# A change to a kernel

A Trainium2 kernel in raw Bass. Each change is traced through the code before it is run; then its result is given, and at the end why.

## The inputs

From the reference program:

~~~python
D_MODEL = 2048
BATCH = 1
SEQ = 256
DEPTH = 1
EPS = 1e-6
SSD_WIDTH = D_MODEL // 2
SSD_HEAD_DIM = 64
SSD_HEADS = SSD_WIDTH // SSD_HEAD_DIM
SSD_GROUPS = 2
SSD_STATE = 128
SSD_CONV = 4
SSD_CHUNK = 128
ATT_WIDTH = D_MODEL - SSD_WIDTH
ATT_HEAD_DIM = 128
ATT_HEADS = ATT_WIDTH // ATT_HEAD_DIM
ATT_KV_HEADS = 4
IDX_HEADS = 16
IDX_HEAD_DIM = 64
IDX_TOPK_MAX = 256
Q_BLOCK = 128
D_FF = 4 * D_MODEL
MIX_WIDTH = SSD_WIDTH + ATT_WIDTH
DT_COL_SCALE = 0.1
N_Z = SSD_WIDTH
N_BC = SSD_GROUPS * SSD_STATE
CONV_CH = SSD_WIDTH + 2 * N_BC
N_DT = SSD_HEADS
N_Q = ATT_HEADS * ATT_HEAD_DIM
N_KV = ATT_KV_HEADS * ATT_HEAD_DIM
N_QI = IDX_HEADS * IDX_HEAD_DIM
N_KI = IDX_HEAD_DIM
N_WI = IDX_HEADS
IN_SIZES = (N_Z, CONV_CH, N_DT, N_Q, N_KV, N_KV, N_QI, N_KI, N_WI)
IN_WIDTH = N_Z + CONV_CH + N_DT + N_Q + 2 * N_KV + N_QI + N_KI + N_WI
N_MIXERS = 4
FOX_HEADS = 16
FOX_HEAD_DIM = D_MODEL // FOX_HEADS
LRU_WIDTH = 2688
LRU_BLOCKS = 16
CONV_WIDTH = 4
LRU_C = 8.0
def setup_inputs(seed=0):
    out = dict(first_inputs(seed))
    for name, value in second_inputs(seed + 1).items():
        if name != "x":
            out[name + "_2"] = value
    return out
def setup_inputs(seed=0):
    import zlib
    import numpy as np
    out = dict(_drawn_inputs(seed))
    spreads = {}
    factors = {'conv_b': 6.945,
     'g_ssd': 12.521,
     'g_q': 8.0,
     'g_k': 8.0,
     'g_kidx': 4.6,
     'g_mlp': 3.274,
     'fox_b_f_2': 24.48,
     'norm_g_2': 8.0}
    for name, (base, spread) in spreads.items():
        noise = np.random.default_rng([zlib.crc32(name.encode()), seed]).standard_normal(out[name].shape)
        drawn = base * np.exp(spread * noise) if base else spread * noise
        out[name] = __import__('jax').numpy.asarray(drawn.astype(out[name].dtype))
    for name, factor in factors.items():
        out[name] = (out[name] * factor).astype(out[name].dtype)
    return out
~~~

## The kernel

This version passes the check below. Parts that the changes do not touch are left out, as marked.

~~~python
from contextlib import ExitStack
import concourse.bass as bass
from concourse import mybir
P = 128
TOK = 256
NT = TOK // P
D = 2048
KT = D // P
EPS = 1e-6
NEG = -1e30
SSD_W, HEADS_S, HD_S, GROUPS, STATE, TAPS = 1024, 16, 64, 2, 128, 4
HPG = HEADS_S // GROUPS
# ... lines 13 to 27 left out
HEADS_F = 16
F = 4 * D
HALF = F // 2
UP = HALF // 512
DOWN = D // 512
HT = HALF // P
# ... lines 34 to 38 left out
SLOTS = HALF // (2 * P)
UNITS = (3, 5, 6, 8, 9, 11, 12)
SUMMED = 2 * len(UNITS)
# ... lines 42 to 52 left out
def hybrid_then_fox(nc, x, g_mix, w_in, conv_w, conv_b, dt_bias, a_log, d_skip, g_ssd, g_q, g_k,
# ... lines 54 to 56 left out
    with ctx:
        def sem(name):
            return ctx.enter_context(nc.semaphore(name))
# ... lines 60 to 87 left out
        def combinations(start, at, which):
            end = start
            for i in which:
                end = summed_blocks(end, at, i)
            return end
        FEW, MORE = range(2), range(2, len(UNITS))
# ... lines 94 to 123 left out
                    [("Z", [P, NT, SSD_W], F32)])
        at = region(at, [("QI", [P, HEADS_I // 2, TOK], F32), ("R", [P, 2, 512], F32)],
                    [("QT", [P, HEADS_A, TOK], F32), ("KTt", [P, KV_A, TOK], F32)])
        at = region(at, [("KI2", [P, NT, 2 * HD_I], F32), ("KIT", [P, TOK], F32), ("SC", [P, 3 * P], F32),
                         ("WK", [P, TOK], F32), ("GT", [P, TOK], F32), ("EQ", [P, TOK], F32),
                         ("CS", [P, TOK], F32), ("M8", [P, 8], F32)],
                    [("Lm", [P, 4, 3 * P], F32), ("V", [P, NT, KV_A * HD], F32)])
        assert combinations(arena, "b", MORE) <= arena + 4 * NT * D
        at = region(arena, [("HB", [P, NT, D], F32)], [("FQ", [P, HEADS_F, TOK], F32)])
        low = region(at, [("hh", [P, HT, TOK], F32R), ("hl", [P, HT, TOK], F32R), ("RB", [P, 2, 512], F32)])
        combinations(low, "g", FEW)
        region(at, [("hh_hl", [P, 2 * HT, TOK], F32)])
        region(at, [("G1", [P, D], F32)])
        at = region(at, [("FK", [P, HEADS_F, TOK], F32)])
        region(at, [("NPf", [P, KT, 2 * HEADS_F], F32R), ("NRf", [P, KT, HEADS_F], F32)])
        low = region(at, [("FV", [P, NT, D], F32), ("PTf", [P, HEADS_F, 3 * P], F32)])
        region(low, [("Lf", [P, 2, 3 * P], F32),
                    ("FS", [P, 10, NT * HEADS_F], F32), ("FB", [P, HEADS_F], F32),
                    ("CT", [HEADS_F, TOK], F32),
                    ("BT", [P, 8, 3 * P], F32), ("Uf", [P, P], F32), ("ONE", [P, P], F32),
                    ("FST", [P, 16], F32), ("RCf", [P, TOK], F32)],
               [("FTT", [2 * HEADS_F, TOK], F32)])
        SM, VB, PR, PC, SQS, DTS, FMm, Um, Vm, MK = (T[n] for n in "SM VB PR PC SQS DTS FMm Um Vm MK".split())
        CB, BM, Y, XD, E, GS, XC, PTm, XDD, ST = (T[n] for n in "CB BM Y XD E GS XC PTm XDD ST".split())
        GR = T["GR"]
        U, Q, K, Z, QI, R, QT, KTt, KI2, KIT = (T[n] for n in "U Q K Z QI R QT KTt KI2 KIT".split())
        SC, WK, GT, EQ, CS, M8, Lm, V = (T[n] for n in "SC WK GT EQ CS M8 Lm V".split())
        HB, FQ, hh, hl, RB, FK, G1, FV, PTf = (T[n] for n in "HB FQ hh hl RB FK G1 FV PTf".split())
        Lf, FS, FB, CT, BT, Uf, ONE = (T[n] for n in "Lf FS FB CT BT Uf ONE".split())
        kept_x = nc.dram_tensor("kept_x", (TOK, D), F32).ap().rearrange("(t p) n -> p t n", p=P)
        kept_turned = nc.dram_tensor("kept_turned", (P, 2 * len(SPILLED), 2, TOK), F32).ap()
        sums = nc.dram_tensor("key_sums", (HEADS_F, TOK), F32).ap()
        FST, G = T["FST"], T["G"]
        narrow = {0: (T["NHm"], T["NRm"], T["NLm"]), 2: (T["NPf"][:, :, 0:HEADS_F], T["NRf"], T["NPf"][:, :, HEADS_F:])}
        NPf = T["NPf"]
        SMT, FTT = T["SMT"], T["FTT"]
        RCm, RCf = T["RCm"], T["RCf"]
        bank = [ctx.enter_context(nc.psum_tensor(f"bank{i}", [P, 512], F32)) for i in range(8)]
        acc = [[bank[0], bank[1]], [bank[2], bank[3]]]
        side = bank[4:8]
        raw_landed = [sem(f"raw_landed{i}") for i in range(4)]
# ... lines 165 to 170 stand in the diff
        x_landed = [sem(f"x_landed{i}") for i in range(8)]
        g_landed = sem("g_landed")
        narrow_landed = sem("narrow_landed")
        narrow_high = sem("narrow_high")
        narrow_low = sem("narrow_low")
        g1_landed = sem("g1_landed")
        vec_landed = sem("vec_landed")
        gs_landed = sem("gs_landed")
        fb_landed = sem("fb_landed")
        sums_stored = sem("sums_stored")
        bias_landed = sem("bias_landed")
        bias_ready = sem("bias_ready")
        x_kept = sem("x_kept")
        x_back = sem("x_back")
        turned_kept = sem("turned_kept")
        turned_back = [sem(f"turned_back{i}") for i in range(2)]
        comb_part = sem("comb_part")
        comb_sums = sem("comb_sums")
        comb_high = sem("comb_high")
        comb_low = sem("comb_low")
        mixed_right = sem("mixed_right")
        mixed_part = sem("mixed_part")
        mixed_sums = sem("mixed_sums")
        mixed_high = sem("mixed_high")
        mixed_low = sem("mixed_low")
        pair_part = sem("pair_part")
        pair_side = sem("pair_side")
        pair_early = sem("pair_early")
        consts_ready = sem("consts_ready")
        pool_order = sem("pool_order")
        dve_order = sem("dve_order")
        act_order = sem("act_order")
        sum_ready = sem("sum_ready")
        ssq_ready = sem("ssq_ready")
        var_ready = sem("var_ready")
        std_ready = sem("std_ready")
        gmix_landed = sem("gmix_landed")
        gains_ready = sem("gains_ready")
        piece_landed = [sem(f"piece_landed{k}") for k in range(KT)]
        piece_high = sem("piece_high")
        opening_low = sem("opening_low")
# ... lines 212 to 252 left out
        B_HALF = UP + 2 * DOWN
        def up_acc(half, n):
            return 2 * n - (1 if half == 0 and n else 0)
        O_DOWN = [up_acc(half, UP) for half in range(2)]
# ... lines 257 to 265 left out
        wide_chunks = ({B_FOX + n for n, (kind, _) in enumerate(FOX) if n and kind in TFORM}
                       | {b0 + half * B_HALF + n for b0 in (B_M1, B_M2) for half in range(2) for n in range(UP)}
                       - narrow_chunks)
        PHASES = {b: (1, 1) for b in narrow_chunks}
        PHASES.update((b, (3, 0)) for b in wide_chunks)
        for b0 in (B_M1, B_M2):
            for half in range(2):
                first = b0 + half * B_HALF + (half == 0)
                lead, rest = ((3, 2), (3, 0)) if half else ((1, 3), (1, 0))
                PHASES.update((b, rest) for b in wide_chunks if first <= b < first + UP)
                PHASES[first, 0] = lead
# ... lines 277 to 328 left out
        def summed_unit(m, half, i):
            return SUMMED * (m // 3) + half * len(UNITS) + i
        def mixed_unit(m, half, c, i):
            return MIXED * (m // 3) + (2 * half + c) * len(UNITS) + i
# ... lines 333 to 336 left out
        def combos(m, i):
            at = "g" if i in FEW else "bx"[m // 3]
            cs, ch, cl = (T[f"{n}{at}{i}"] for n in ("CS", "CH", "CL"))
            tile = 2 * UNITS[i]
# ... lines 341 to 345 left out
        def left(tile, k):
            return P if k == 0 and tile // 2 in UNITS else TOK
        def after_slot(b, s):
            return 4 * b + s + 1
# ... lines 350 to 370 left out
            ins.then_inc(side_free[uses[name][0]], 1)
        def bc(ap, n):
            return ap.unsqueeze(2).broadcast_to([P, ap.shape[1], n])
        def heads(ap, n):
            return ap.rearrange("p (h d) -> p h d", d=n)
        def ctr(k):
            return (slice(0, P), slice(P, 3 * P))[k]
        @block.sync
        def _(sp):
            def chunk(w, b, j, k0, col):
                if not (isinstance(b, int) and b == 0):
                    sp.wait_ge(chunk_used, 4 * b + j - 3)
                src = w[k0 * P:(k0 + 4) * P, col].rearrange("(k p) n -> p k n", p=P)
                sp.dma_start(slot(raw, b, j), src).then_inc(raw_landed[j], 16)
            def panel(w, b, k0, col):
                for j in range(4):
                    chunk(w, b, j, k0 + 4 * j, slice(col, col + 512))
            def turned_part(i):
                k0, k1 = SPILLED[i]
                return XHL[:, k0:k1, :, :].bitcast(F32), kept_turned[:, 2 * i:2 * i + 2, :, :]
            def turned_store(i):
                here, there = turned_part(i)
                sp.dma_start(there, here).then_inc(turned_kept, 16)
            def turned_load(m, i):
                if i == 0:
                    sp.wait_ge(turned_kept, 96 * (m // 3 + 1))
                here, there = turned_part(i)
                sp.dma_start(here, there).then_inc(turned_back[i // 3], 16)
            def half_panels(w, b, col, kept={}, after={}):
                for j in range(4):
                    sp.wait_ge(chunk_used, 4 * b + j - 3)
                    c, r = col + 256 * (j // 2), 8 * P * (j % 2)
                    sp.dma_start(slot(raw, b, j).rearrange("p a (c n) -> p (a c) n", n=256),
                                 w[r:r + 8 * P, c:c + 256].rearrange("(k p) n -> p k n", p=P))\
                      .then_inc(raw_landed[j], 16)
                    if j in kept:
                        at = (slice(0, P), kept[j] // 2, slice(1024 * (kept[j] % 2), 1024 * (kept[j] % 2) + 1024))
                        sp.wait_ge(sum_ready, 12)
                        sp.dma_start(kept_x[at], X[at]).then_inc(x_kept, 16)
                    if j in after:
                        after[j]()
            def narrow_weights(w, dst, col, width, n0):
                sp.dma_start(dst[:, :, n0:n0 + width], w[:, col:col + width].rearrange("(k p) n -> p k n", p=P))\
                  .then_inc(narrow_landed, 16)
            def mlp(w_a, w_b, b0, last_gain=None):
                m = 3 if last_gain is not None else 1
                for half in range(2):
                    b = b0 + half * B_HALF
                    if half == 0:
                        panel(w_a, b, 0, half * HALF)
                    else:
                        half_panels(w_a, b, half * HALF, after={0: lambda: [turned_load(m, q) for q in range(3, 6)]})
                    for n in range(1, UP):
                        kept = {1: {1: 0, 3: 1}, 2: {1: 2, 3: 3}} if half == 0 and last_gain is not None else {}
                        half_panels(w_a, b + n, half * HALF + 512 * n, kept.get(n, {}))
                        if half == 0 and n >= 2:
                            turned_store(n - 2)
                    for c in range(2):
                        for i in range(SLOTS):
                            bi, j = b + UP + 4 * c + i // 4, i % 4
                            sp.wait_ge(chunk_used, 4 * bi + j - 3)
                            r = half * HALF + 2 * P * i
                            sp.dma_start(slot(raw, bi, j).rearrange("p (k c) n -> p k (c n)", k=2),
                                         w_b[r:r + 2 * P, PAIR * c:PAIR * c + PAIR].rearrange("(k p) n -> p k n", p=P))\
                              .then_inc(raw_landed[j], 16)
                            if half == 0 and c and i == 15:
                                for q in range(3):
                                    turned_load(m, q)
                            if half and c and last_gain is not None and i == 1:
# ... lines 440 to 446 stand in the diff
            def x_part(i, c0, width):
                cols = slice(c0, c0 + width)
                sp.dma_start(X[:, :, cols], x[0].rearrange("(t p) n -> p t n", p=P)[:, :, cols])\
                  .then_inc(x_landed[i], 16)
            x_part(0, 0, 256)
            for k in range(KT):
                sp.dma_start(slot(raw, B_WIN, k // 4)[:, k % 4, :], w_in[0][k * P:(k + 1) * P, C_QI:C_QI + 512])\
                  .then_inc(piece_landed[k], 16)
                if k % 2 == 0 and k < KT - 2:
                    x_part(k // 2 + 1, 128 * k + 256, 256)
            for n in range(1, len(WIN)):
                for j in range(4):
                    chunk(w_in[0], B_WIN + n, j, 4 * j, slice(WIN[n][1], WIN[n][1] + 512))
                    if n == 1 and j == 2:
                        narrow_weights(w_in[0], narrow[0][1], C_KI, W_KW, 0)
                        narrow_weights(w_in[0], narrow[0][1], C_DT, HEADS_S, W_KW)
            for n in range(DOWN):
                panel(w_out[0], B_WOUT + n, 0, 512 * n)
            mlp(w_up[0], w_down[0], B_M1)
            for n, (kind, col) in enumerate(FOX):
                if kind in TFORM and n:
                    half_panels(fox_w_in[0], B_FOX + n, col)
                else:
                    panel(fox_w_in[0], B_FOX + n, 0, col)
                if n == 0:
                    narrow_weights(fox_w_in[0], narrow[2][1], 3 * D, HEADS_F, 0)
            for n in range(DOWN):
                panel(fox_w_out[0], B_FOUT + n, 0, 512 * n)
                if n == 0:
                    sp.dma_start(G1[:, :], norm_g[0, 1].unsqueeze(0).broadcast_to([P, D])).then_inc(g1_landed, 16)
            mlp(mlp_w1[0], mlp_w2[0], B_M2, norm_g[0, 3])
            for t in range(NT):
                for q in range(4):
                    cols = slice(512 * q, 512 * q + 512)
                    sp.wait_ge(x_final, 4 * t + q + 1)
                    sp.dma_start(out[0, t * P:(t + 1) * P, cols], X[:, t, cols]).then_inc(out_stored, 16)
            sp.wait_ge(out_stored, 128)
        def landed(b, j):
            return 16 * b
        def split(b, j):
            return 4 * b + j - 3
        @block.gpsimd
        def _(pool):
            def causal(t):
                pool.memset(t[:, :], 0.0).then_inc(pool_order, 1)
            def causal_select(t):
                for c in (0, 2 * P):
                    last = pool.affine_select(out=t[:, c:c + P], in_=t[:, c:c + P], compare_op=ALU.is_ge,
                                              fill=NEG, base=0, pattern=[[-1, P]], channel_multiplier=1)
                return last
# ... lines 497 to 520 left out
            pool.wait_ge(chunk_used, 4 * B_FOX)
# ... lines 522 to 547 left out
        def _(act):
# ... lines 549 to 559 left out
            def take_quarter(m, q):
                if m == 1:
                    act.wait_ge(chunk_used, 4 * (B_WOUT + DOWN - 1) + q + 1)
# ... lines 563 to 590 left out
            def square_sums(which, q, src):
                act.wait_ge(ssq_ready, 4 * which + q + 1)
                after(act.activation(junk[:, :], src[0], ACT.Square, accum_out=ssq[:, 0, q:q + 1]))
                act.activation(junk[:, :], src[1], ACT.Square, accum_out=ssq[:, 1, q:q + 1]).then_inc(ssq_ready, 1)
            def squares(which, q):
                if which == 2:
                    act.wait_ge(chunk_used, 4 * (B_FOUT + q) + 4)
                    square_sums(which, q, [acc[(O_FOUT + q) % 2][t][:, :] for t in range(NT)])
                else:
                    act.wait_ge(sum_ready, 4 * (which - which // 3) + q + 1)
                    src = HB if which == 4 else X
                    square_sums(which, q, [src[:, t, 512 * q:512 * q + 512] for t in range(NT)])
# ... lines 603 to 612 left out
            def take(kind, o, n, b):
                if kind in ("xbc", "fq", "fk"):
                    return
                act.wait_ge(chunk_used, 4 * b + 4)
# ... lines 617 to 634 left out
            def mlp(b0, o0, u0, which):
                m = 3 if which == 4 else 1
                def pair_slot(b, half, c, s):
                    if s in UNITS:
                        i = UNITS.index(s)
                        n = mixed_unit(m, half, c, i)
# ... lines 641 to 646 left out
                def whole(u, o, b):
                    act.wait_ge(chunk_used, 4 * b + 4)
# ... lines 649 to 651 left out
                def part(u, o, b, j):
                    act.wait_ge(chunk_used, 4 * b + j + 1)
# ... lines 654 to 664 left out
                def hidden(j, half, n, b):
                    if j >= 2:
                        if half == 0 and n == 0:
                            return
                        u, e, wide, tile = up_acc(half, n), 1, False, 4 * n
                    else:
                        n, b = n - 1, b - 1
                        if n < 0:
                            return
                        u, e, wide, tile = up_acc(half, n + 1) - 1, 3, half == 0 and n == 0, 4 * n + 2
                        if wide:
                            tile = 4 * n
                    o, u = o0 + half * O_HALF + u, u0 + half * U_HALF[0] + u
                    if j % 2:
                        high(u, half, tile, wide)
                        if tile // 2 - 1 in UNITS:
                            i = UNITS.index(tile // 2 - 1)
                            act.wait_ge(comb_sums, summed_unit(m, half, i) + 1)
                            for cs, ch, _ in combos(m, i):
                                ins = act.activation(ch, cs, ACT.Copy)
                            ins.then_inc(comb_high, 1)
                    elif wide:
                        whole(u, o, b)
                    else:
                        part(u, o, b, e)
                for half in range(2):
                    b = b0 + half * B_HALF
                    if half:
                        act.wait_ge(pair_part, parts(m, 0, 1) + 5)
                    for n in range(UP):
                        for j in range(4):
                            if n or j >= (2 if half else 3 if which == 1 else 4):
                                hi(b + n, j)
                            if which == 4 and half == 0 and (n, j) in ((1, 2), (2, 0), (2, 2), (3, 0)):
                                squares(3, (2 * n + j // 2) - 3)
                            hidden(j, half, n, b + n)
                    od = o0 + half * O_HALF + O_DOWN[half]
                    for c in range(2):
                        bp = b + UP + 4 * c
                        for s in range(SLOTS):
                            pair_slot(bp, half, c, s)
# ... lines 706 to 712 stand in the diff
                                    act.activation(RB[:, 0, :], acc[od % 2][0][:, :], ACT.Copy)\
                                       .then_inc(acc_freed[od % 2][0], 1)
                            if half and c and s in (2, 4):
                                squares(which, s // 2 - 1)
                            if half and c and which == 1 and s == 15:
                                take_quarter(2, 0)
                                take_quarter(2, 1)
                    if half == 0:
                        hi(b + UP + 8, 0)
                        hi(b + UP + 8, 1)
            def piece(k):
                act.wait_ge(piece_landed[k], 16)
                h, w = (slot(z, B_WIN, k // 4)[:, k % 4, :] for z in (wh, raw))
                act.activation(h, w, ACT.Copy).then_inc(piece_high, 1)
            def first_squares(q):
                act.wait_ge(x_landed[2 * q], 16)
                act.wait_ge(x_landed[2 * q + 1], 16)
                for t in range(NT):
                    ins = act.activation(junk[:, :], X[:, t, 512 * q:512 * q + 512], ACT.Square,
                                         accum_out=ssq[:, t, q:q + 1])
                    if t < NT - 1 or q < 3:
                        after(ins)
                if q == 3:
                    ins.then_inc(ssq_ready, 1)
            act.dma_start(GR[:, :], g_mix[0].rearrange("(k p) -> k p", p=P)).then_inc(gmix_landed, 16)
            wait_full(act, "gmix")
            free(act.activation(gT[:, 0:KT], side_bank("gmix")[:, 0:KT], ACT.Copy), "gmix")
            wait_emptied(act, "gmix")
            for n in range(8):
                if n == 0:
                    piece(0)
                take_pair(0, n)
                if n:
                    piece(2 * n)
                piece(2 * n + 1)
                if n in (2, 4):
                    first_squares(n // 2 - 1)
            hi(B_WIN + 1, 0)
            first_squares(2)
            first_squares(3)
            def dt_logs(T, asked, told):
# ... lines 754 to 882 left out
            def fox_part(n, j):
                acc_o = fox_acc(n) + j // 2
                act.wait_ge(chunk_used, 4 * (B_FOX + n) + j + 1)
# ... lines 886 to 919 left out
            def fox_high(n):
                act.wait_ge(chunk_used, 4 * (B_FOUT - 1) + n // 2 + 1)
# ... lines 922 to 987 left out
            for t in range(NT):
                if t == 0:
                    act.wait_ge(norm_tokens, 1)
                else:
                    act.wait_ge(chunk_used, 4 * (B_FOUT + DOWN))
# ... lines 993 to 1018 left out
        def _(dve):
# ... lines 1020 to 1101 left out
            def add_panel(o, b, q, dst, scale=None, first=False):
                dve.wait_ge(chunk_used, 4 * b + 4)
                cols = slice(512 * q, 512 * q + 512)
                for t in range(NT):
                    src = acc[o % 2][t][:, :]
                    if first:
# ... lines 1108 to 1114 left out
            def take(kind, o, n, b):
                dve.wait_ge(chunk_used, 4 * b + 4)
# ... lines 1117 to 1172 left out
            def mlp(b0, o0, u0, dst, m):
# ... lines 1174 to 1198 left out
                def hidden(j, half, n):
# ... lines 1200 to 1207 left out
                        u, wide = up_acc(half, n + 1) - 1, half == 0 and n == 0
                        tile = 4 * n if wide else 4 * n + 2
                    o, u = o0 + half * O_HALF + u, u0 + half * U_HALF[0] + u
                    mixed = tile // 2 - 1 in UNITS
                    if j % 2:
                        low(u, half, tile, wide)
                        if mixed:
                            combos_low(half, UNITS.index(tile // 2 - 1))
                    else:
                        if mixed:
                            i = UNITS.index(tile // 2 - 1)
                            combos_sums(half, i, u - 1)
                            dve.wait_ge(comb_sums, summed_unit(m, half, i) + 1)
                        square(u, o, wide)
                def combos_sums(half, i, u):
                    s0, s1, s2, s3 = (combo(m, i, q)[0] for q in range(4))
                    a11, a21, a12, a22 = (RB[:, k, t * P:(t + 1) * P] for k in range(2) for t in range(2))
                    n = summed_unit(m, half, i)
                    if m == 3 and i >= 2:
                        dve.wait_ge(x_kept, 64)
                        dve.wait_ge(ssq_ready, 17)
                    if half:
                        dve.wait_ge(chunk_used, 4 * (b0 + B_HALF))
                    dve.wait_ge(sq_ready, 2 * u + 2)
                    dve.tensor_tensor(s0, a22, a21, ALU.subtract).then_inc(comb_part, 1)
                    dve.tensor_tensor(s2, a21, a11, ALU.subtract)
                    dve.wait_ge(comb_part, 2 * n + 1)
                    dve.tensor_tensor(s1, a11, s0, ALU.add).then_inc(comb_part, 1)
                    dve.wait_ge(comb_part, 2 * n + 2)
                    dve.tensor_tensor(s3, a12, s1, ALU.subtract).then_inc(comb_sums, 1)
                def combos_low(half, i):
                    dve.wait_ge(comb_high, summed_unit(m, half, i) + 1)
                    for cs, ch, cl in combos(m, i):
                        ins = dve.tensor_tensor(cl, cs, ch.bitcast(F32), ALU.subtract)
                    ins.then_inc(comb_low, 1)
                def pair_slot(b, half, c, s):
                    j = s % 4
                    if s not in UNITS:
                        lo(b + s // 4, j)
                        return
                    i = UNITS.index(s)
# ... lines 1249 to 1255 stand in the diff
                    dve.tensor_tensor(w[1], w[1], w[3], ALU.add).then_inc(mixed_right, 1)
                    dve.wait_ge(mixed_right, n + 1)
                    dve.tensor_tensor(t1, w[0], w[1], ALU.add).then_inc(mixed_part, 1)
                    dve.wait_ge(mixed_part, n + 1)
                    dve.tensor_tensor(t0, t1, w[3], ALU.subtract)
                    dve.tensor_tensor(t2, t1, w[2], ALU.add).then_inc(mixed_sums, 1)
                    dve.wait_ge(mixed_sums, n + 1)
                    lo(b + s // 4, j)
                    dve.wait_ge(mixed_high, n + 1)
                    at = i % 2
                    dve.tensor_tensor(TL[at][:, :, :], TS[at][:, :, :], TH[at][:, :, :].bitcast(F32), ALU.subtract)\
                       .then_inc(mixed_low, 1)
                def add(t, c, src, first=False):
                    d = dst[:, t, 512 * c:512 * c + 512]
                    if first:
                        return dve.tensor_scalar(d, src, scale[:, t:t + 1], None, ALU.mult)
                    return dve.scalar_tensor_tensor(out=d, in0=src, scalar=scale[:, t:t + 1], in1=d,
                                                    op0=ALU.mult, op1=ALU.add)
                def products(b, half, c, o):
                    r0, r1 = RB[:, 0, :], RB[:, 1, :]
                    first = m == 3 and half == 0
                    if c:
                        q6, q7, p5 = side[1], side[2], side[3]
                        freed = [(pair_side, 8 * (m // 3) + 4 * half + i + 1) for i in range(4)]
# ... lines 1280 to 1286 stand in the diff
                    add(0, c, r0, first).then_inc(pair_part, 1)
                    dve.wait_ge(*freed[1])
                    dve.wait_ge(pair_part, n + 1)
                    dve.tensor_tensor(r0, r1, p5[:, :], ALU.subtract).then_inc(pair_part, 1)
                    dve.wait_ge(pair_part, n + 2)
                    add(0, c + 1, r0, first).then_inc(pair_part, 1)
                    dve.tensor_tensor(r1, r1, q7[:, :], ALU.add).then_inc(freed[2][0], 1)
                    dve.wait_ge(*freed[2])
                    dve.wait_ge(pair_part, n + 3)
                    dve.tensor_tensor(r0, r1, p5[:, :], ALU.subtract).then_inc(freed[3][0], 1)
                    dve.wait_ge(*freed[3])
                    add(1, c + 1, r0, first).then_inc(pair_part, 1)
                def direct(b, half):
                    n = parts(m, half, 0)
                    dve.wait_ge(chunk_used, 4 * (b + 4))
                    dve.wait_ge(pair_part, n + 4)
                    dve.tensor_tensor(RB[:, 0, :], side[2][:, :], RB[:, 1, :], ALU.subtract).then_inc(pair_part, 1)
                    add(0, 0, side[0][:, :])
                    add(0, 1, side[1][:, :])
                    add(1, 1, side[3][:, :])
                    dve.wait_ge(pair_part, n + 5)
                    add(1, 0, RB[:, 0, :], m == 3 and half == 0).then_inc(pair_part, 1)
                    dve.wait_ge(pair_part, n + 6)
                    if half:
                        for q in range(2):
                            dve.engine_nop().then_inc(sum_ready, 1)
                def direct_first(o, half):
                    dve.wait_ge(pair_early, 2 * (m // 3) + half + 1)
                    dve.wait_ge(pair_part, parts(m, half, 1) + 4)
                    dve.tensor_tensor(RB[:, 0, :], acc[o % 2][1][:, :], RB[:, 1, :], ALU.subtract)\
                       .then_inc(acc_freed[o % 2][1], 1)
                    add(0, 2, acc[o % 2][0][:, :]).then_inc(acc_freed[o % 2][0], 1)
                def direct_last(o, half):
                    dve.wait_ge(acc_freed[o % 2][1], o // 2 + 1)
                    add(1, 2, RB[:, 0, :], m == 3).then_inc(pair_part, 1)
                    dve.wait_ge(pair_part, parts(m, half, 1) + 5)
                def direct_second(b, o):
                    dve.wait_ge(chunk_used, 4 * (b + 4))
                    for t in range(NT):
                        add(t, 3, acc[(o + 1) % 2][t][:, :]).then_inc(acc_freed[(o + 1) % 2][t], 1)
                for half in range(2):
                    b, od = b0 + half * B_HALF, o0 + half * O_HALF + O_DOWN[half]
                    for n in range(UP):
# ... lines 1330 to 1333 left out
                    for c in range(2):
                        bp = b + UP + 4 * c
                        for s in range(SLOTS):
                            pair_slot(bp, half, c, s)
                            if c == 0 and s < 2:
                                hidden(s, half, UP)
                            if half == 0 and c == 0 and m == 3 and s == 7:
                                inverse_square(3, 17)
                            if c and s == 1:
                                direct(b + UP, half)
                            if s == UNITS[-1] + 2:
                                products(bp, half, c, od)
# ... lines 1346 to 1350 left out
                    if half == 0:
                        lo(b + UP + 8, 0)
                        direct_first(od + 2, 0)
                        lo(b + UP + 8, 1)
                        direct_second(b + UP + 4, od + 2)
# ... lines 1356 to 1767 left out
            def last_sums(o, add):
                mine = [rstd[:, 5, t:t + 1] for t in range(NT)]
                def summed_up(t, c):
                    if t == NT - 1 and c:
                        dve.wait_ge(chunk_used, 4 * B_END)
# ... lines 1773 to 1864 left out
        def _(pe):
# ... lines 1866 to 1870 left out
            def rows(b, j, o_par, first, last, k0, h=XH, l=XL, tokens=range(NT), used=chunk_used):
                pe.wait_ge(lo_ready, split(b, j))
                for kk in range(4):
                    for t in tokens:
# ... lines 1875 to 1877 left out
                        pe.matmul(o, sh, mh, start=first and kk == 0, stop=False)
                        pe.matmul(o, sh, ml, start=False, stop=False)
                        mm = pe.matmul(o, sl, mh, start=False, stop=last and kk == 3)
                if used is not None:
                    mm.then_inc(used, 1)
            def cols(b, j, o_par, first, last, k0):
                pe.wait_ge(lo_ready, split(b, j))
                for kk in range(4):
                    mm = k_tile(b, j, kk, o_par, first and kk == 0, last and kk == 3, k0 + kk)
                mm.then_inc(chunk_used, 1)
            def half_cols(b, o, back=0):
                for j in range(4):
# ... lines 1890 to 1905 left out
                    mm.then_inc(chunk_used, 1)
                    yield j
            def k_tile(b, j, kk, o_par, first, last, k):
                for f in range(4):
# ... lines 1910 to 1912 left out
                    pe.matmul(o, sh, mh, start=first and f % 2 == 0, stop=False, skip_group_check=True)
                    pe.matmul(o, sh, ml, start=False, stop=False, skip_group_check=True)
                    mm = pe.matmul(o, sl, mh, start=False, stop=last, skip_group_check=True)
# ... lines 1916 to 1922 left out
            def opening_panel():
# ... lines 1924 to 1928 left out
                for k in range(KT):
# ... lines 1930 to 1935 left out
                    if k % 4 == 3:
                        mm.then_inc(chunk_used, 1)
# ... lines 1938 to 1973 left out
            def normed_panel(m, b, o):
# ... lines 1975 to 1984 left out
                for k in range(KT):
# ... lines 1986 to 1992 left out
                    if k % 4 == 3:
                        mm.then_inc(chunk_used, 1)
                    if k == 1:
                        pe.wait_ge(sum_ready, 4 * (m - 1) + 2)
                        for n in (2, 3):
                            turn_token(m, n, 1)
                    elif k % 4 == 1 and k < 12:
                        turn_quarter(m, k // 4 + 1)
            def panel(form, b, o, plan={}, slot=0):
                acc_wait(o)
                for j in range(4):
                    if form is cols:
                        cols(b, j, o % 2, j == 0, j == 3, 4 * j)
                    else:
                        rows(b, j, o % 2, j == 0, j == 3, 4 * j)
                    side_work(plan, slot + j)
            def three(bk, a, w, first=False, last=False):
                pe.matmul(bk[:, :], a[0], w[0], start=first, stop=False)
                pe.matmul(bk[:, :], a[0], w[1], start=False, stop=False)
                return pe.matmul(bk[:, :], a[1], w[0], start=False, stop=last)
            def eight(b, s, banks, early=None):
                j = s % 4
                pe.wait_ge(lo_ready, split(b + s // 4, j))
                order = [(k, t, c) for k in range(2) for t in range(NT) for c in range(2)]
                if early is not None:
                    order.sort(key=lambda at: at[2])
                for n, (k, t, c) in enumerate(order):
                    a = [z[:, 2 * s + k, t * P:(t + 1) * P] for z in (hh, hl)]
                    mm = three(banks[2 * t + c], a, [slot(z, b + s // 4, j)[:, 2 * k + c, :] for z in (wh, wl)],
                               s == 0 and k == 0, s == SLOTS - 1 and k == 1)
                    if early is not None and n == 3:
                        mm.then_inc(early, 1)
                mm.then_inc(chunk_used, 1)
            def seven(m, b, half, c, s, banks, sums):
                j, i = s % 4, UNITS.index(s)
                n, first, last = summed_unit(m, half, i), i == 0, s == UNITS[-1]
                w11, w_right, w21, w22 = ([slot(z, b + s // 4, j)[:, q, :] for z in (wh, wl)] for q in range(4))
                t1, t2, t4 = ([th, tl] for _, th, tl in mixes(i))
                s1, s2, s3, s4 = (combo(m, i, q)[1:] for q in range(4))
                a11, a12 = ([z[:, 2 * s + k, 0:P] for z in (hh, hl)] for k in range(2))
                a22 = [z[:, 2 * s + 1, P:2 * P] for z in (hh, hl)]
                p1, q6, q7, p5 = sums
                pe.wait_ge(lo_ready, split(b + s // 4, j))
                three(p1, a11, w11, first, last)
# ... lines 2037 to 2047 stand in the diff
                    for n in range(UP):
                        if half == 0 and n == 0 and m == 3:
                            normed_panel(m, b, o)
                        elif half == 0 and n == 0:
                            first_panel(cols, m, b, o)
                        else:
                            for j in half_cols(b + n, o + up_acc(half, n),
                                               48 * (m // 3 + 1) if half and n == 0 else 0):
                                pass
                    od = o + O_DOWN[half]
                    for c in range(2):
                        bp = b + UP + 4 * c
                        sums = [acc[od % 2][0], acc[od % 2][1], acc[(od + 1) % 2][0], acc[(od + 1) % 2][1]]
                        banks = side
                        if c:
                            sums, banks = side, [acc[(od + 2 + i % 2) % 2][i // 2] for i in range(4)]
                        for s in range(SLOTS):
                            if c == 0:
                                pe.wait_ge(hl_ready, 2 * (u + (s if half else up_acc(half, s // 2 + 1))) + 2)
                            if s == 0 and half:
                                pe.wait_ge(pair_part, parts(m, 0, 1) + 4)
                            if s == (0 if c else UNITS[0]):
                                acc_wait(od + 2 * c)
                                acc_wait(od + 2 * c + 1)
                            if c and s == UNITS[0]:
                                pe.wait_ge(pair_part, parts(m, 0, 0) + 6)
                            if s in UNITS:
                                seven(m, bp, half, c, s, banks, sums)
                            elif not (half and c and s >= SLOTS - 2):
                                eight(bp, s, banks, pair_early if c and s == SLOTS - 1 else None)
                            if half and c and m == 1 and s == 13:
                                pe.wait_ge(pair_side, 8)
                                turn_quarter(2, 0)
                last_slots(m, bp, banks)
            def last_slots(m, b, banks):
                def blocks(s, t, c):
                    for k in range(2):
                        a = [z[:, 2 * s + k, t * P:(t + 1) * P] for z in (hh, hl)]
                        mm = three(banks[2 * t + c], a, [slot(z, b + s // 4, s % 4)[:, 2 * k + c, :] for z in (wh, wl)],
                                   False, s == SLOTS - 1 and k == 1)
                    return mm
                for n, (s1, c1) in enumerate([(s, c) for c in range(2) for s in (SLOTS - 2, SLOTS - 1)] if m == 1 else []):
# ... lines 2090 to 2093 left out
                    if c1:
                        mm.then_inc(chunk_used, 1)
# ... lines 2096 to 2099 left out
                for t, c in [(t, c) for t in range(NT) for c in range(2)] if m == 3 else []:
                    for s in (SLOTS - 2, SLOTS - 1):
# ... lines 2102 to 2104 left out
                        if t and c:
                            mm.then_inc(chunk_used, 1)
# ... lines 2107 to 2146 left out
            def fill(name):
# ... lines 2148 to 2256 left out
                else:
                    pe.wait_ge(step["lf_ready"], 1)
                    pe.wait_ge(consts_ready, 4)
                    first, second = FS[:, 7, 0:HEADS_F], FS[:, 7, HEADS_F:]
                    pe.matmul(bk[0:HEADS_F, 0:P], first, Uf[:, :], start=True, stop=True)
                    pe.matmul(bk[0:HEADS_F, P:TOK], first, ONE[:, :], start=True, stop=False)
# ... lines 2263 to 2308 left out
            for t in range(NT):
                for j in (2, 3):
# ... lines 2311 to 2314 left out
                    rows(B_FOUT + n, j, (O_FOUT + n) % 2, False, j == 3, 4 * j, tokens=[t],
                         used=chunk_used if t else norm_tokens if j == 3 else None)
# ... lines 2317 to 2334 left out
~~~

## The check

Each version is built for the chip and then run in the instruction-level simulator with its race detector on. The run must end, and the outputs must be finite and agree with the reference within bounds. A version can fail by a data race, a semaphore race, a deadlock, NaN or inf, wrong values, a read of memory that it has not written, or a refusal by the build. The simulator fills memory that was never written with NaN and refuses most reads of bytes that still belong to an earlier tile. The race detector takes semaphore waits and drains, with what follows from them, as order. Queue order serves between TensorE's matmuls and transposes, except in the row-tile case below; on another engine it does not order a compute instruction's write after an earlier compute instruction's read, whatever the distance. It also counts as data races, when nothing orders them, two engines on one PSUM bank and 32-partition quadrant, reads included; two matmuls from different row tiles of one tiling mode into one bank and quadrant; and two Pool instructions in which different Q7 cores both read or both write the same 16 partitions, the cores being counted from each operand's start partition. A wait on an engine's compute instruction covers its earlier compute instructions. Most reads of SBUF or PSUM bytes last written under another tensor's name are refused, padding included.

## Change 1, to the kernel above

~~~diff
--- before.py
+++ after.py
@@ -165,6 +165,7 @@
         hi_ready = sem("hi_ready")
         lo_ready = sem("lo_ready")
         chunk_used = sem("chunk_used")
+        unit_done = sem("unit_done")
         acc_freed = [[sem(f"acc_freed{p}{b}") for b in range(2)] for p in range(2)]
         side_full = [sem(f"side_full{i}") for i in range(4)]
         side_free = [sem(f"side_free{i}") for i in range(4)]
@@ -440,7 +441,7 @@
                                 sp.dma_start(G[:, :], last_gain.unsqueeze(0).broadcast_to([P, D])).then_inc(g_landed, 16)
                     if half and last_gain is not None:
                         sp.wait_ge(x_kept, 64)
-                        sp.wait_ge(chunk_used, after_slot(b + UP + 4, UNITS[-1]))
+                        sp.wait_ge(unit_done, mixed_unit(m, half, 1, len(UNITS)))
                         for i in range(4):
                             at = (slice(0, P), i // 2, slice(1024 * (i % 2), 1024 * (i % 2) + 1024))
                             sp.dma_start(X[at], kept_x[at]).then_inc(x_back, 16)
@@ -706,7 +707,7 @@
                             if c == 0 and s < 2:
                                 hidden(s, half, UP, b + UP)
                             if s == UNITS[-1] + 2:
-                                act.wait_ge(chunk_used, after_slot(bp, UNITS[-1]))
+                                act.wait_ge(unit_done, mixed_unit(which, half, c, len(UNITS)))
                                 if c:
                                     act.activation(RB[:, 0, :], side[0][:, :], ACT.Copy).then_inc(pair_side, 1)
                                 else:
@@ -1249,7 +1250,10 @@
                     n = mixed_unit(m, half, c, i)
                     w = [slot(raw, b + s // 4, j)[:, q, :] for q in range(4)]
                     dve.wait_ge(raw_landed[j], landed(b + s // 4, j))
-                    dve.wait_ge(chunk_used, after_slot(b, UNITS[i - 2]) if i >= 2 else 4 * b)
+                    if i >= 2:
+                        dve.wait_ge(unit_done, n - 1)
+                    else:
+                        dve.wait_ge(chunk_used, 4 * b)
                     if half == 0 and c == 0 and i == 0:
                         dve.wait_ge(turned_kept, 96 * (m // 3 + 1))
                     (t0, _, _), (t1, _, _), (t2, _, _) = mixes(i)
@@ -1280,7 +1284,7 @@
                     else:
                         q6, q7, p5 = acc[o % 2][1], acc[(o + 1) % 2][0], acc[(o + 1) % 2][1]
                         freed = [(acc_freed[(o + i // 2) % 2][i % 2], (o + i // 2) // 2 + 1) for i in range(4)]
-                    dve.wait_ge(chunk_used, after_slot(b, UNITS[-1]))
+                    dve.wait_ge(unit_done, mixed_unit(m, half, c, len(UNITS)))
                     n, c = parts(m, half, c), 2 * c
                     dve.wait_ge(*freed[0])
                     dve.tensor_tensor(r1, q6[:, :], r0, ALU.subtract).then_inc(freed[1][0], 1)
@@ -2037,11 +2041,11 @@
                 three(banks[0], a12, w21)
                 pe.wait_ge(comb_low, n + 1)
                 three(banks[1], s4, w22)
-                three(q7, s3, w_right, first, last)
+                three(q7, s3, w_right, first, last).then_inc(chunk_used, 1)
                 pe.wait_ge(mixed_low, mixed_unit(m, half, c, i) + 1)
                 three(p5, s1, t1, first, last)
                 three(q6, s2, t2, first, last)
-                three(banks[2], a22, t4).then_inc(chunk_used, 1)
+                three(banks[2], a22, t4).then_inc(unit_done, 1)
             def mlp(m, b0, o0, u0):
                 for half in range(2):
                     b, o, u = b0 + half * B_HALF, o0 + half * O_HALF, u0 + half * U_HALF[0]
~~~

### Trace

1. The hunks in order.
 - Hunk 1 adds semaphore `unit_done`.
 - Hunk 2 (SP) moves the wait before the four `x_back` loads into `X` from `chunk_used` to `unit_done`.
 - Hunk 3 (ACT) does the same before the `RB` copies of a sum bank.
 - Hunk 4 (DVE `pair_slot`) changes the wait that guards reuse of the mix tiles: `unit_done >= n - 1` for i >= 2, and `chunk_used >= 4 * b` otherwise.
 - Hunk 5 (DVE `products`) changes the wait before the PSUM sums are read.
 - Hunk 6 (PE `seven`) moves the `chunk_used` increment from the last matmul to the `q7` one, and puts `unit_done` on the last.

2. Counts of `unit_done`. `seven` runs once per (m, half, c, i), so it adds 7 per pass, and `mixed_unit` is `MIXED * (m // 3) + (2 * half + c) * 7 + i`. `MIXED` itself is in a left-out line; four passes of 7 make 28 per mlp. First pass: i=2 gives n=2, wait >= 1, so unit 0 is done. Middle: m=1, half 1, c 0, i=3 gives n=17, wait >= 16, so units 0 to 15 are done and the tile of unit 15 (parity 1, like i=3) is free. Last: i=6 at m=3 gives n=55, wait >= 54, which covers unit 53. The counts fit.

3. The `len(UNITS)` waits. Does ACT's `which` index correctly? The code tests it for 1 and 4, and `4 // 3` is 1, like `3 // 3`. Values are 7, 14, 21, 28, then 35 up to 56. PE alone increments the semaphore, in program order, so no wait can be met by a different increment. Each value is reached without PE needing anything from the waiter first: `seven` at s=12 comes before ACT and DVE act at s=14. No deadlock arises.

4. Hunk 4, i < 2: `chunk_used >= 4 * b` requires slot 15 of the previous pass, or the up panels. The slot-15 `eight` follows slot 12's last matmul, and the Trainium skill's tensor engine page states that matmuls start and complete in program order. The older units' tiles are free.

5. Does the earlier `chunk_used` free weight slots too soon? `seven` reads w11 for `p1`, w21 for `banks[0]`, w22 for `banks[1]` and w_right for `q7`. What follows reads s1, t1, s2, t2, a22 and t4, none of them in `slot(wh/wl, ...)`. DVE reads raw `w` for t0, t1, t2, waits `mixed_sums >= n + 1`, and only then runs `lo`, on which PE's `lo_ready` wait depends. So DVE's raw reads end before `q7`. Weight slots are safely released.

6. Which other waiters on `chunk_used` sit exactly on a unit slot and protect something other than a weight slot? The remaining tail of `seven` (`p5`, `q6`, `banks[2]`) reads mix tiles `th, tl`, combos s1, s2 and `hh`/`hl`. The combos are rewritten in half 1 after `chunk_used >= 4 * (b0 + B_HALF)`, past slot 15, so that is closed. `X` under the m=3 combos is covered by hunk 2.

7. The mix tiles: where do they lie? The region lines are left out, but `pair_slot` writes them for the first time behind `dve.wait_ge(turned_kept, 96 * (m // 3 + 1))`. That waits for all six `turned_store` DMAs, which read `XHL`. The only other write near it, `w[1]`, is in raw. So mix tiles are laid over the spilled parts of `XHL`. Sizes agree: `kept_turned` has 2 x 2 x 256 fp32 per part, 4096 B per partition, 24576 B for six. TH and TL of one parity, three blocks of 512 fp32 each, take 12288 B, exactly three parts.

8. When does SP write those parts back? In half 0, c=1, i=15: `bi = b + UP + 4 + 3`, j=3, so the wait is `chunk_used >= 4 * bi + 0`, which is 4 * (b + UP + 4) + 12. That is slot 11's increment. Then `turned_load(m, q)` for q 0 to 2 writes `XHL[:, k0:k1, :, :]`. Slot 11 is UNITS[5], parity 1, the last odd unit of the half.

9. The second load: half 1, `half_panels` at j=0 waits `4 * b - 3`, b = b0 + B_HALF. That is 4 * (b - 4) + 13, slot 12's increment, and `after[0]` loads parts 3 to 5. Slot 12 is UNITS[6], parity 0, the last even unit. The two waits fall exactly on the last reader of each parity, so these waits guard the mix tiles.

10. Does another wait close it? `turned_load` at i=0 waits only `turned_kept >= 96`, already reached in half 0. SP waits on no `unit_done` here; hunk 2 touches only m=3, half 1, after the passes. With the new code slot 11's `chunk_used` fires at `q7`; PE then still waits `mixed_low`, and reads t1, t2, t4. DVE may even still be writing `TL[1]`. The DMA into the same bytes is unordered with those reads and that write.

11. Is this real on a schedule? SP sends the slot-15 weights and then the load at once; a race detector needs no overlap in time, only the lack of an order. It is met first in m=1, half 0, c=1, at slot 11, and again at slot 12.

12. Remaining places: hunks 3 and 5 read sum banks only after the seventh unit's last matmul. PE is then on the other four banks. One more semaphore leaves the visible count under the 256 on the core, of which some are reserved.

13. Weighing: the counts, weight slots and PSUM sums close. The turned loads keep waiting on `chunk_used`, which no longer covers the mix-tile reads. The exact layout is unprinted, yet the turned_kept wait, the sizes and both wait values point to one overlay. A data race between the SP loads into `XHL` and PE's t1, t2, t4 reads is forecast.

Verdict before the run: it fails with a data race (chance of passing: 7 in 100).

### Result

The version failed with a data race.

~~~text
RaceCondition: Single-core race (core 0)
WRITE(XHL_72) without proper synchronization with prior op READ(TH1_65) which is PE instruction #3973, but this WRITE is only synchronized with PE instructions through #3970. The current op is SDMA packets on HWDGE queue of SP (qSPDynamicHW) engines 0,1,2,3,4,5,6,7,8,9,10,11,12,13,14,15 (#152 on engine 0).
Prior Instruction I-11937 :  PE Matmult out=[dt.float32@bank7_set:[[512, 128], [1, 512]]] in=[dt.float32r@TH1_65_set:[[1536, 128], [1, 512]], dt.float32r@CLb5_131_set:[[384, 128], [1, 128]]] start_tensor_calc=False stop_tensor_calc=False tile_size=(128, 128) tile_position=(0, 0) 
Current Instruction I-439 :  SP DMACopy wait:S[turned_kept]>=96 out=[dt.float32@XHL_72_set:[[8192, 128], [1, 1024]]] in=[dt.float32@kept_turned_set:[[6144, 128], [1, 1024]]] queue=qSPDynamicHW mode=Copy oob_is_err=True cce_op=AluOpType.bypass single_packet=False ant_dge_precooked=True  update:S[turned_back0]+=16
~~~

## Trying a fix

Step 10 found it, with step 8's load: the write to `XHL_72` is `turned_load` part 0, beside `turned_kept` >= 96. PE #3973 ends unit 5's `p5` trio, reading `TH1_65`; #3970 is `q7`, now carrying `chunk_used`. Step 9's load has the same fault at unit 6.

~~~diff
--- before.py
+++ after.py
@@ -396,4 +396,6 @@
                 if i == 0:
                     sp.wait_ge(turned_kept, 96 * (m // 3 + 1))
+                if i % 3 == 0:
+                    sp.wait_ge(unit_done, mixed_unit(m, 0, 1, len(UNITS) - 1 + i // 3))
                 here, there = turned_part(i)
                 sp.dma_start(here, there).then_inc(turned_back[i // 3], 16)
~~~

For m=1 the waits are 13 and 14, so the loads follow units 5 and 6 of half 0's second pass; `MIXED` shifts them for m=3. SP has already sent the weights through slot 15, and those units need no turned load, so no deadlock arises. The early `chunk_used` on `q7` stays. The remaining risk is a left-out wait that took a unit's `chunk_used` as its end. Chance of passing: 88 in 100.

The patched version passed the check.

The run confirms that the patched version passes with `chunk_used` still on `q7`; it was not run on a chip. The patch orders both loads, for both values of `m`, after the last matmul of the unit whose mix tiles they overwrite. The only overlap that it takes away, that of each load with its unit's last matmuls, is the fault itself. No run tested the wait for 13 and the wait for 14 apart, so the need for the second rests on step 9.

## Why change 1 failed

The rule is the check's: a write must be ordered after every earlier read of the same bytes, and across engines only semaphore waits and drains, with what follows from them, give that order.

In the kernel before change 1 the increment of `chunk_used` sat on the last matmul of `seven`, `three(banks[2], a22, t4)`, so SP's waits for the weight slots also covered the reads of the mix tiles.

A chip is exposed too: the engines synchronise only through semaphores, and PE still waits on `mixed_low` after releasing the slot, so the load can replace tiles not yet read. How often it would is not run.

The trace in hindsight. The forecast of the trace was right. Steps 8 and 10 decided it, and they hold: 4 * (b + UP + 4) + 12 is `after_slot` of 11, and no other wait closes it. The message's row steps agree with step 7: 1536 fp32 for the mix tile is 6144 B, and 6144 fp32 for `kept_turned` is 24576 B.

Step 7's overlay was inferred, since the region lines are left out; the message settles it for TH1 and the first load. The second race, at slot 12, is not shown by the message; the patched version orders that load as well. Step 2's 28 increments per mlp follow from the printed loops; that the waits for m=3, the patch's included, match them rests on the unprinted `MIXED`.

To carry over. When a semaphore increment moves to an earlier instruction, list every waiter on that semaphore, DMA issuers included, and check which buffers each wait guarded beyond the one the increment is named for. Work out which increment each wait value falls on, above all where a tile shares bytes with another name.
